# A change to a kernel

A Trainium2 kernel in raw Bass. Each change is traced through the code before it is run; then its result is given, and at the end why.

## The inputs

From the reference program:

~~~python
D_MODEL = 1024
BATCH = 1
SEQ = 256
DEPTH = 2
DEC_BATCH = 8
DEC_SEQ = 1
PAST_LEN = 2048
PAGE_SIZE = 128
N_EVEN = (DEPTH + 1) // 2
N_ODD = DEPTH // 2
ALPHA = (2 * DEPTH) ** 0.25
BETA = (8 * DEPTH) ** -0.25
LN_EPS = 1e-5
MIX_WIDTH = D_MODEL
A_HEADS = 4
A_DK = 128
A_DV = 128
A_WIDTH = A_HEADS * A_DV
A_CHUNK = 64
B_WIDTH = MIX_WIDTH - A_WIDTH
POOL_SIZES = (2, 4, 8, 16)
B_GROUPS = len(POOL_SIZES)
B_GW = B_WIDTH // B_GROUPS
POOL_CTX = max(POOL_SIZES) - 1
IN_A_WIDTH = 2 * A_HEADS * A_DK + 2 * A_WIDTH + B_WIDTH
C_HEADS = 16
C_KV_HEADS = 2
C_GROUP = C_HEADS // C_KV_HEADS
C_HD = 64
WINDOW = 128
C_SCALE = C_HD ** -0.5
IN_C_WIDTH = (C_HEADS + 2 * C_KV_HEADS) * C_HD
N_MEM = 256
M_HEADS = 4
M_HD = D_MODEL // M_HEADS
M_SCALE = M_HD ** -0.5
PEER_HEADS = 8
N_KEYS = 128
N_EXPERTS = N_KEYS * N_KEYS
PEER_DQ = 256
PEER_TOPK = 16
PEER_BLOCK = 128
kernel_name = 'hybrid_hgrn2_pool_swa_peer_step'
F32 = jnp.float32
~~~

The reference program's inputs, by name, type and shape:

~~~text
x_prompt: float32 [1, 256, 1024]
x_sample: float32 [8, 1, 1024]
mem_prompt: float32 [1, 256, 1024]
state_hgrn: float32 [1, 8, 4, 128, 128]
state_pool: float32 [1, 8, 15, 512]
cache_swa_k: float32 [1, 8, 128, 2, 64]
cache_swa_v: float32 [1, 8, 128, 2, 64]
cache_mem_k: float32 [2, 8, 256, 4, 256]
cache_mem_v: float32 [2, 8, 256, 4, 256]
w_in_a: float32 [1, 1024, 2560]
hgrn_gamma: float32 [2, 512]
hgrn_norm_g: float32 [1, 512]
pool_w: float32 [1, 4, 128, 128]
pool_scale: float32 [1, 512]
w_out_a: float32 [1, 1024, 1024]
w_in_c: float32 [1, 1024, 1280]
attn_sinks: float32 [1, 16]
w_out_c: float32 [1, 1024, 1024]
mem_wq: float32 [2, 1024, 1024]
mem_wkv: float32 [2, 1024, 2048]
mem_wo: float32 [2, 1024, 1024]
peer_wq: float32 [2, 1024, 2048]
peer_subkeys: float32 [2, 8, 2, 128, 128]
peer_u: float32 [2, 16384, 1024]
peer_v: float32 [2, 16384, 1024]
ln_g: float32 [2, 3, 1024]
ln_b: float32 [2, 3, 1024]
~~~

## The kernel

This version passes the check below. Parts that the changes do not touch are left out, as marked.

~~~python
from contextlib import ExitStack
import concourse.bass as bass
from concourse import mybir
F32 = mybir.dt.float32
F32R = mybir.dt.float32r
F16 = mybir.dt.float16
U32 = mybir.dt.uint32
ALU = mybir.AluOpType
ACT = mybir.ActivationFunctionType
AX = mybir.AxisListType.X
P = 128
D = 1024
# ... lines 13 to 17 left out
LAYERS = 2
# ... lines 19 to 22 left out
CHUNK = 64
LEVELS = tuple(1 << i for i in range(6))
# ... lines 25 to 32 left out
PH = 8
TOPK = 16
NKEYS = 128
# ... lines 36 to 46 left out
        step = Step(nc, io, top)
# ... lines 48 to 61 left out
class Step:
    def __init__(self, nc, io, top):
# ... lines 64 to 78 left out
        self.ps = top.enter_context(nc.psum_tensor("banks", [P, 8, 512], F32))
# ... lines 80 to 88 left out
        self.v_split = nc.alloc_semaphore("v_half_slab_split")
# ... lines 90 to 100 left out
        for layer in range(LAYERS):
# ... lines 102 to 126 left out
    def sem(self, name):
        s = self.nc.alloc_semaphore(name)
        self.layer_sems.append(s)
        return s
    def link(self, engine, name, instruction, wait=True):
        sem = {"vector": self.vector_done, "scalar": self.scalar_done, "gpsimd": self.gpsimd_done}[name]
        self.count[name] += 1
        instruction.then_inc(sem, 1)
        if wait:
            engine.wait_ge(sem, self.count[name])
# ... lines 137 to 139 left out
    def slot_free(self, sp, n):
# ... lines 141 to 145 left out
        else:
            sp.wait_ge(self.u_product if kind == "u" else self.v_split, 2 * (k + 1))
# ... lines 148 to 174 left out
    def load_values(self, sp, layer, b, part):
        sp.dma_start(self.cache[1][:, b], self.io["cache_v"][layer, b]).then_inc(self.values_loaded[part], 16)
# ... lines 177 to 204 left out
def slabs_split(step, pool, n, halves=(0,)):
    for g in halves:
        pool.wait_ge(step.slab_lo_ready[g], step.split_number[n] + 1)
def product(step, pe, n, bank, s_part=None, operand=None, width=T, between=None, s_from=0, s_ahead=None):
# ... lines 209 to 221 left out
        last = nc.tensor.matmul(out, wl[:, c, :], xh[:, c, :], start=False, stop=(c == DC - 1))
# ... lines 223 to 228 left out
MEAN_BANK, VAR_BANK = 6, 7
class Fold:
    def __init__(self, step, layer, which, count, room, split=0, chunks=0, operand=None, first_bank=3, mixed=(None, None)):
        self.operand, self.first_bank = operand or step.operand, first_bank
        self.mixed_written, self.ahead_split = mixed
        self.step, self.layer, self.which, self.count, self.split, self.chunks = step, layer, which, count, split, chunks
        self.base = step.used
        self.query = self.base + DC
        number_slabs(step, self.base, DC + count)
        self.tag = tag = f"{'mixer' if which == 0 else 'cross'}_{layer}"
        self.sub = layer * 3 + which
        part = lambda n, k: room[:, n * T:(n + k) * T]
        self.squares = part(0, DC).rearrange("p (c t) -> p c t", c=DC)
        self.total, self.square_sum, self.minus_mean = part(DC, 1), part(DC + 1, 1), part(DC + 2, 1)
        self.rstd_q = part(DC + 3, 1)
        self.columns = room[:, (DC + 4) * T:(DC + 4) * T + 2 * count].rearrange("p (k w) -> p k w", w=2)
        self.mixed_hi = step.sem(f"mixed_chunk_hi_ready_{tag}")
        self.mixed_lo = step.sem(f"mixed_chunk_split_{tag}")
        self.res = step.sem(f"residual_chunk_ready_{tag}")
        self.added = step.sem(f"residual_chunk_added_{tag}")
        self.scaled_hi = step.sem(f"scaled_chunk_hi_ready_{tag}")
        self.scaled_lo = step.sem(f"scaled_chunk_split_{tag}")
        self.mean = step.sem(f"mean_ready_{tag}")
        self.centred = step.sem(f"centred_chunk_ready_{tag}")
        self.squared = step.sem(f"squared_chunk_ready_{tag}")
        self.summed = step.sem(f"squares_added_{tag}")
        self.var = step.sem(f"variance_ready_{tag}")
        self.std = step.sem(f"deviation_ready_{tag}")
        self.rstd_ready = step.sem(f"reciprocal_ready_{tag}")
        self.cols = step.sem(f"query_scale_shift_columns_copied_{tag}")
        self.read = step.sem(f"query_chunk_read_{tag}")
        self.corrected = step.sem(f"query_chunk_corrected_{tag}")
        self.shifted = step.sem(f"query_chunk_shifted_{tag}")
# ... lines 262 to 267 left out
    def tensor(self, pe, late=None):
        step, nc = self.step, self.step.nc
        mean, var = step.ps[:, MEAN_BANK, 0:T], step.ps[:, VAR_BANK, 0:T]
# ... lines 271 to 281 left out
        for k in range(self.count):
            if k == 0 and self.first_bank < 3:
                pe.wait_ge(self.res, DC - 3 + self.first_bank - 1)
            if k >= QUERY_BANKS:
                pe.wait_ge(self.cols, k - QUERY_BANKS + 1)
# ... lines 287 to 289 left out
            if k == 1:
# ... lines 291 to 293 left out
                last.then_inc(self.var, 1)
    def scalar(self, act, result, scale, after, before_last=None):
        step, nc = self.step, self.step.nc
# ... lines 297 to 315 left out
        def columns(k):
            act.wait_ge(step.product_done, step.product_count(self.query + k))
            nc.scalar.activation(self.columns[:, k, :], step.ps[:, self.bank(k), T:TX], ACT.Copy,
                                 scale=scale).then_inc(self.cols, 1)
        def shift(k):
# ... lines 321 to 328 left out
        act.wait_ge(self.var, 1)
        nc.scalar.activation(step.rstd[:], step.ps[:, VAR_BANK, 0:T], ACT.Sqrt, bias=step.eps).then_inc(self.std, 1)
# ... lines 331 to 351 left out
    def vector(self, dve, result, scale, after, ready=None):
        step, nc = self.step, self.step.nc
# ... lines 354 to 371 left out
        for j in range(DC):
# ... lines 373 to 377 left out
            nc.vector.scalar_tensor_tensor(out=step.x[:, j, :], in0=step.x[:, j, :], scalar=ALPHA,
                                           in1=step.ps[:, j % 3, 0:T], op0=ALU.mult, op1=ALU.add).then_inc(self.res, 1)
# ... lines 380 to 387 left out
        dve.wait_ge(self.std, 1)
# ... lines 389 to 395 left out
        def correct(k):
            dve.wait_ge(self.cols, k + 1)
            nc.vector.tensor_tensor(result(k), step.ps[:, self.bank(k), 0:T], self.rstd_q, ALU.mult).then_inc(self.read, 1)
            dve.wait_ge(self.read, k + 1)
            nc.vector.scalar_tensor_tensor(out=result(k), in0=self.minus_mean, scalar=self.columns[:, k, 0:1],
                                           in1=result(k), op0=ALU.mult, op1=ALU.add).then_inc(self.corrected, 1)
# ... lines 402 to 414 left out
    def gpsimd(self, pool):
        step, nc = self.step, self.step.nc
        x = step.x
        for j in range(DC + self.count):
# ... lines 419 to 421 left out
            if 1 <= c < DC - 1:
# ... lines 423 to 425 left out
                nc.gpsimd.tensor_tensor(self.total, self.total if c >= 2 else x[:, 0, :], x[:, c, :],
                                        ALU.add).then_inc(self.added, 1)
# ... lines 428 to 431 left out
def attention_to_peer_query(step, layer, block):
    nc, io, ps = step.nc, step.io, step.ps
    L = f"_{layer}"
# ... lines 435 to 441 left out
    step.big = at("expert_activations", [P, NKEYS, T], 0)
# ... lines 443 to 455 left out
    nothing = lambda n: None
# ... lines 457 to 461 left out
    with ExitStack() as c1:
        room = step.squares[:].rearrange("p c t -> p (c t)")[:, 0:2 * D]
# ... lines 464 to 517 left out
        def _(pool):
# ... lines 519 to 525 left out
            for j in range(DC):
                pool.wait_ge(s_xn, j + 1)
                nc.gpsimd.tensor_scalar(step.x[:, j, :], step.x[:, j, :], step.ln[:, layer * 3, 0, j:j + 1],
                                        step.ln[:, layer * 3, 1, j:j + 1], ALU.mult, ALU.add).then_inc(s_xg, 1)
# ... lines 530 to 753 left out
class MemoryProducts:
    def __init__(self, step, layer, base, mem, bank):
        self.step, self.base, self.mem, self.bank_of = step, base, mem, bank
        self.values_T = None
        self.read = step.sem(f"memory_chunk_copied{layer}")
        self.copied = step.sem(f"memory_value_chunk_copied{layer}")
        self.turned = step.sem(f"memory_value_chunk_transposed{layer}")
# ... lines 761 to 776 left out
        step, nc = self.step, self.step.nc
# ... lines 778 to 785 left out
        step, nc = self.step, self.step.nc
# ... lines 787 to 790 left out
def hgrn_pool_mixer(step, layer):
    nc, io, ps = step.nc, step.io, step.ps
    H4 = HEADS_A
    NP, NS = H4 * TP, H4 * TS
    base = step.used
    with ExitStack() as ctx:
# ... lines 797 to 823 left out
        NB = 3
# ... lines 825 to 841 left out
        def difference(dve, i):
            if i >= NB:
                dve.wait_ge(s_pd, 2 + i - NB + 1)
            half = LEVELS[i]
# ... lines 846 to 869 left out
        with ExitStack() as c1, nc.Block("mixer_in", no_gpsimd_drain=True) as block:
# ... lines 871 to 996 left out
            def _(dve):
# ... lines 998 to 1013 left out
                def level_mask(i):
                    half = (LEVELS + (CHUNK,))[i]
                    halves = lambda ap: ap.rearrange("p (n two t) -> p n two t", two=2, t=half)
# ... lines 1017 to 1020 left out
                def decays(n):
                    if n == 0:
# ... lines 1023 to 1025 left out
                        nc.vector.tensor_scalar(kk[:], fg[:], -1.0, 1.0, ALU.mult, ALU.add).then_inc(s_kk, 1)
                        dve.wait_ge(s_ln, 1)
                    elif n <= H4:
                        cols = slice((n - 1) * TP, n * TP)
                        nc.vector.tensor_tensor_scan(cum[:, cols], smask[:], lf[:, cols], 0.0, ALU.mult, ALU.add).then_inc(s_b, 1)
# ... lines 1031 to 1066 left out
        base = step.used
        with ExitStack() as c1, nc.Block("mixer_attention", no_gpsimd_drain=True) as block:
            NL = len(LEVELS)
            att, part = lf[:, 0:NP], out_h[:, 0:NP]
# ... lines 1071 to 1073 left out
            sums = sb("sample_window_sums", [P, H4, TS], c1)
# ... lines 1075 to 1300 left out
            def _(pool):
# ... lines 1302 to 1322 left out
                for g in range(H4):
                    low(7 + g, (0, 1))
                    shift = 1 << g
# ... lines 1326 to 1329 left out
                    nc.gpsimd.tensor_tensor(dst[:, g - without:, first:], src[:, g - skipped:, first:],
                                            src[:, g - skipped:, first - shift:W - shift], ALU.add).then_inc(s_win, 1)
# ... lines 1332 to 1342 left out
            def _(dve):
                link = lambda ins, wait=True: step.link(dve, "vector", ins, wait)
                def masked(n, bank, mask):
# ... lines 1346 to 1352 left out
                    half = CHUNK if n == 1 else LEVELS[n - 2]
# ... lines 1354 to 1366 left out
                    nc.vector.tensor_tensor(later(att), later(att), later(part), ALU.add).then_inc(s_ad, 1)
# ... lines 1368 to 1431 left out
def window_mixer(step, layer, block):
    nc, io, ps = step.nc, step.io, step.ps
    base = step.used
    with ExitStack() as ctx:
# ... lines 1436 to 1449 left out
        PAIRS = TS * KV
# ... lines 1451 to 1503 left out
        base = step.used
        with ExitStack() as c1:
            NB = 3
# ... lines 1507 to 1661 left out
            def _(dve):
# ... lines 1663 to 1665 left out
                def head_scores(h):
# ... lines 1667 to 1670 left out
                    nc.vector.tensor_tensor(sc[:, b, :], ps[:, h % 2, 0:3 * P], step.masks, ALU.add).then_inc(s_mk, 1)
# ... lines 1672 to 1784 left out
    nc, io, ps = step.nc, step.io, step.ps
    L = f"_{layer}"
# ... lines 1787 to 1801 left out
        over, step.layer_sems = step.layer_sems, []
        peer_down(step, layer, block, big, rows, gates, ahead, read, gated, over)
PLAIN = 48
GROUP = 4
# ... lines 1806 to 1814 left out
def peer_up(step, layer, block, big, qT, scratch, query_part, row_index, row_gate, ahead):
    nc, io, ps = step.nc, step.io, step.ps
    L = f"_{layer}"
    base = step.used
# ... lines 1819 to 1830 left out
    NB = 3
# ... lines 1832 to 1835 left out
    with ExitStack() as c1:
# ... lines 1837 to 1847 left out
        cols = late[:, 0:NB * GROUP * P // 2].bitcast(F16).rearrange("p (b k n) -> p b k n", b=NB, k=GROUP)
# ... lines 1849 to 1883 left out
        def _(pool):
            def split(i, s, first=False):
                for g in range(2):
                    pool.wait_ge(s_hi, 2 * (SLOTS * i + s) + g + 1)
                    buf = (2 * s + g) % 4
                    part = first_hi if first and s < 2 else hi
# ... lines 1890 to 1899 left out
        def _(pe):
# ... lines 1901 to 1921 left out
            def up(i, s, first, late=None):
                if first and s < 2:
                    pe.wait_ge(query.cols, 11 + s)
# ... lines 1925 to 1931 left out
                part = first_hi if first and s < 2 else hi
# ... lines 1933 to 1984 left out
        def _(act):
# ... lines 1986 to 2007 left out
            def one_hot_columns(g):
                if g >= NB:
                    act.wait_ge(s_gp, g - NB + 1)
                for k in range(GROUP):
                    last = nc.scalar.activation(cols[:, g % NB, k, :], step.iota, ACT.Abs, scale=-1.0,
# ... lines 2013 to 2015 left out
                nc.scalar.activation(cols[:, g % NB], cols[:, g % NB], ACT.Relu, scale=-1.0,
# ... lines 2017 to 2048 left out
        def _(dve):
# ... lines 2050 to 2057 left out
            part = take(PH * TOPK, U32).rearrange("p (h n) -> p h n", h=PH)
            partf = take(PH * TOPK).rearrange("p (h n) -> p h n", h=PH)
            cand2 = rest.rearrange("p k n -> p (k n)").rearrange("p (h n) -> p h n", h=PH)
            def route(t, heads, score, chosen):
                NQ, H = 2 * heads, slice(0, heads)
# ... lines 2063 to 2080 left out
                link(nc.vector.tensor_tensor(cand[:, H].rearrange("p h (a b) -> p h a b", a=TOPK),
                                             v4[:, :, 0, :].unsqueeze(3).to_broadcast(shape),
                                             v4[:, :, 1, :].unsqueeze(2).to_broadcast(shape), ALU.add))
# ... lines 2084 to 2101 left out
                for half, (op, by) in enumerate(((ALU.logical_shift_right, 4), (ALU.bitwise_and, TOPK - 1))):
                    link(nc.vector.tensor_scalar(part[:, H], sel[:, H], by, None, op))
                    link(nc.vector.tensor_copy(partf[:, H], part[:, H]))
# ... lines 2105 to 2109 left out
                    link(nc.vector.tensor_tensor(e4, e4, idxf[:, H, half, :].unsqueeze(2).to_broadcast(shape), ALU.mult))
                    link(nc.vector.reduce_sum(chosen(half), eq, axis=AX))
                nc.vector.tensor_copy(partf[:, 0, 0:1], part[:, 0, 0:1]).then_inc(s_rt, 1)
# ... lines 2113 to 2140 left out
            def decoded_rows():
# ... lines 2142 to 2145 left out
                link(nc.vector.scalar_tensor_tensor(out=row_f[:, 0, :], in0=pick_s[:, 1, :], scalar=float(NKEYS), in1=pick_s[:, 0, :],
                                                    op0=ALU.mult, op1=ALU.add))
                link(nc.vector.scalar_tensor_tensor(out=row_f[:, 1, :], in0=pick_s[:, 0, :], scalar=float(NKEYS), in1=pick_s[:, 1, :],
                                                    op0=ALU.mult, op1=ALU.add))
                link(nc.vector.tensor_scalar(row_f[:, 1, :], row_f[:, 1, :], float(TS), token, ALU.mult, ALU.add))
                if layer:
                    link(nc.vector.tensor_scalar(row_f[:, 0, :], row_f[:, 0, :], float(layer * NKEYS * NKEYS), None, ALU.add))
                dve.wait_ge(s_w, 3)
                for r in range(2):
                    lanes, some = slice(64 * r, 64 * r + 64), slice(8 * r, 8 * r + 8)
                    nc.vector.tensor_copy(row_index[lanes], row_f[lanes, :, some])
                    nc.vector.tensor_copy(row_gate[lanes, :], pick_s[lanes, 2, some])
            def one_hots(g):
# ... lines 2159 to 2161 left out
                if g % 2 == 0:
                    nc.vector.tensor_tensor(cols[:, g % NB], iota.unsqueeze(1).to_broadcast(shape),
                                            selT[:, 1, g * GROUP:(g + 1) * GROUP].unsqueeze(2).to_broadcast(shape),
                                            ALU.is_equal)
                for k in range(GROUP):
                    token = slice(g * GROUP + k, g * GROUP + k + 1)
# ... lines 2168 to 2178 left out
            for n in range(PLAIN, NKEYS):
# ... lines 2180 to 2190 left out
                if n == NKEYS - 2:
                    dve.wait_ge(s_wh, 1)
                    nc.vector.tensor_tensor(wl[:], big[:, 0, 0:TP], wh[:].bitcast(F32), ALU.subtract)
                    for g in range(2):
                        dve.wait_ge(s_vh, g + 1)
                        nc.vector.tensor_tensor(first_v_lo[:, chunks_of(g), :], step.slab(v_slot)[:, chunks_of(g), :],
                                                hi[:, g].bitcast(F32), ALU.subtract).then_inc(step.v_split, 1)
# ... lines 2198 to 2205 left out
PAIRS = (PAIRS_END - PAIRS_FROM) // CYCLE
SINGLES = NKEYS - 2 * PAIRS
# ... lines 2208 to 2212 left out
def single(n):
    assert not in_pair(n)
    return n - sum(in_pair(m) for m in range(n))
# ... lines 2216 to 2224 left out
def peer_down(step, layer, block, big, row_index, row_gate, ahead, s_read, s_gated, over):
    nc, io, ps = step.nc, step.io, step.ps
    L = f"_{layer}"
    base = step.used
    vb = step.slabs[base][1]
    HALF = D // 2
    NG = TOPK // 2
    NB = 4
    room = step.squares[:].rearrange("p c t -> p (c t)")
    dense = room[:, 0:NKEYS * TS]
    own = room[:, 1536:1536 + NG * 32].rearrange("p (j n) -> p j n", n=32)
    hidden = room[:, 1808:1808 + NG]
    token_of = room[:, 1816:1816 + TS]
    group_of = room[:, 1824:1824 + TS]
    small = lambda t: (room[:, 2048 + 20 * t:2060 + 20 * t], room[:, 2060 + 20 * t:2062 + 20 * t],
                       room[:, 2062 + 20 * t:2063 + 20 * t], room[:, 2063 + 20 * t:2064 + 20 * t])
    flat = big[:].rearrange("p n t -> p (n t)")
    z = [flat[:, 0:D], flat[:, D:2 * D], flat[0:TS, 2 * D:3 * D]]
    FREED = -(-3 * D // T)
    TOKENS_AT = (13, 16, 19, 21, 23, 25)
    norm = TokenNorm(step, layer, z, small, base + SINGLES if layer + 1 < LAYERS else None)
    with ExitStack() as c1:
        got_at = (nc.sbuf_base + 31) // 32 * 32
        got = step.sb("gathered_rows" + L, [P, NB, D], ctx=c1)
        first_hi = ahead[2][:, 0:2].rearrange("p b c m -> p (b c m)")
        first_lo = ahead[3][:].rearrange("p c m -> p (c m)")
        w_at = (nc.sbuf_base + 31) // 32 * 32
        wh = step.sb("w_hi" + L, [P, 2, TP], F32R, ctx=c1)
        wl = step.sb("w_lo" + L, [P, 2, TP], F32R, ctx=c1)
        v_at = step.operand_at + (w_at - step.operand_at) % SAME_PLACE
        assert v_at + 2 * 4 * HALF * 4 <= step.operand_end
        hi, lo = (nc.alloc_sbuf_tensor_at(f"v_{name}" + L, [P, 4, HALF], F32R, offset=v_at + k * 4 * HALF * 4)
                  for k, name in enumerate(("hi", "lo")))
        third_at = step.x_at + (w_at - step.x_at) % SAME_PLACE
        assert third_at + 4 * HALF * 4 <= step.x_at + DC * T * 4
        third_hi, third_lo = (nc.alloc_sbuf_tensor_at(f"third_v_{name}" + L, [P, 2, HALF], F32R, offset=third_at + k * 2 * HALF * 4)
                              for k, name in enumerate(("hi", "lo")))
        flat2 = lambda part: part.rearrange("p b f -> p (b f)")
        v_hi_of = lambda k: third_hi[:] if buffer_of(k) == 2 else hi[:, 2 * buffer_of(k):2 * buffer_of(k) + 2, :]
        v_lo_of = lambda k: third_lo[:] if buffer_of(k) == 2 else lo[:, 2 * buffer_of(k):2 * buffer_of(k) + 2, :]
        w_hi_of = lambda k: ahead[0][:] if buffer_of(k) == 2 else wh[:, buffer_of(k), :]
        w_lo_of = lambda k: ahead[1][:] if buffer_of(k) == 2 else wl[:, buffer_of(k), :]
# ... lines 2267 to 2270 left out
        assert low_at + PER_PAIR * HALF * 4 <= got_at + NB * D * 4
        pair_lo = nc.alloc_sbuf_tensor_at("pair_v_lo" + L, [P, PER_PAIR, HALF], F32R, offset=low_at)
        pair_sum = nc.alloc_sbuf_tensor_at("pair_v_sums" + L, [P, PER_PAIR, HALF], F32, offset=low_at)
        big_at = step.attention_at
        high_at = big_at + 3 * D * 4
        high_at += (parts_at - high_at) % SAME_PLACE
        pair_hi = nc.alloc_sbuf_tensor_at("pair_v_hi" + L, [P, PER_PAIR, HALF], F32R, offset=high_at)
        pair_v = nc.alloc_sbuf_tensor_at("pair_v" + L, [P, 2, D], F32, offset=high_at + PER_PAIR * HALF * 4)
        PASSED = -(-(high_at + PER_PAIR * HALF * 4 + 2 * D * 4 - big_at) // (4 * T))
# ... lines 2280 to 2294 left out
        s_wl = step.sem("w_lo_ready" + L)
# ... lines 2296 to 2316 left out
        def _(sp):
            def refill(n):
                k = single(n)
                sp.wait_ge(step.v_split, 2 * (vb + k + 1 - SLOTS))
                sp.dma_start(step.ring[:, k % SLOTS, :], io["v"][layer * P + n]).then_inc(step.slab_ready[k % SLOTS], 16)
            def pair_load(pair):
# ... lines 2323 to 2326 left out
                else:
                    sp.wait_ge(s_wl, PASSED - 1)
# ... lines 2329 to 2340 left out
            step.loaded = base + SINGLES
            step.load_until(sp, base + SINGLES + SLOTS)
            norm.sync(sp)
        @block.gpsimd
        def _(pool):
            pool.wait_ge(step.v_split, 2 * vb + 2)
# ... lines 2347 to 2367 left out
            norm.gpsimd(pool, pair_sems)
        @block.scalar
        def _(act):
            def high(n):
                step.wait_slab(act, base + n)
                for g in range(2):
                    if n >= 2:
                        act.wait_ge(s_y, 2 * n + g - 3)
                    if g:
                        nc.scalar.activation(w_hi_of(n), big[:, n, 0:TP], ACT.Copy).then_inc(s_wh, 1)
                    nc.scalar.activation(v_hi_of(n)[:, g, :], step.ring[:, n % SLOTS, g * HALF:(g + 1) * HALF],
                                         ACT.Copy).then_inc(s_hi, 1)
            def whole_high(n):
                k = single(n)
# ... lines 2382 to 2384 left out
                nc.scalar.activation(flat2(v_hi_of(k)), step.ring[:, k % SLOTS, :], ACT.Copy).then_inc(s_hi, 2)
                nc.scalar.activation(w_hi_of(k), big[:, n, 0:TP], ACT.Copy).then_inc(s_wh, 1)
# ... lines 2387 to 2393 left out
            def first_half_high(pair):
                act.wait_ge(s_pl[0], 16 * (pair + 1))
                used(pair, 1)
                nc.scalar.activation(pair_hi[:, 4, :], pair_v[:, 0, 0:HALF], ACT.Copy).then_inc(s_pvh, 1)
# ... lines 2398 to 2411 left out
            for n in range(1, MIXED_FROM):
# ... lines 2413 to 2421 left out
                if n == SUM_FROM:
                    act.wait_ge(s_val, NG // NB)
                    for g in range(2):
                        nc.scalar.activation(got[:, 0, g * HALF:(g + 1) * HALF], ps[:, 6 + g, :], ACT.Copy).then_inc(s_part, 1)
                for r in range(6):
                    if n == TOKENS_AT[r] + 1:
                        t, g, a, b = token_round(r)
                        act.wait_ge(s_xt, r + 1)
                        act.wait_ge(s_wl, FREED - 1)
                        nc.scalar.activation(z[t][:, g * HALF:(g + 1) * HALF], ps[0:b - a, 5, :], ACT.Copy,
                                             scale=ALPHA).then_inc(s_xc, 1)
                if n == DECODED_STD_AT:
                    act.wait_ge(s_var, 1)
                    stats, mv, std, shift = small(2)
                    nc.scalar.activation(std[0:TS], mv[0:TS, 1:2], ACT.Sqrt, bias=step.eps[0:TS]).then_inc(s_std, 1)
            act.wait_ge(s_ys, 1)
            act.wait_ge(s_wl, PASSED - 1)
# ... lines 2439 to 2455 left out
            norm.scalar(act)
        @block.vector
        def _(dve):
            def w_low(n):
                k = single(n)
                dve.wait_ge(s_wh, k)
                nc.vector.tensor_tensor(w_lo_of(k), big[:, n, 0:TP], w_hi_of(k).bitcast(F32), ALU.subtract).then_inc(s_wl, 1)
            def low(n):
                for g in range(2):
# ... lines 2465 to 2467 left out
                    nc.vector.tensor_tensor(v_lo_of(n)[:, g, :], step.ring[:, n % SLOTS, g * HALF:(g + 1) * HALF],
                                            v_hi_of(n)[:, g, :].bitcast(F32), ALU.subtract).then_inc(step.v_split, 1)
            def whole_low(n):
                k = single(n)
                w_low(n)
                dve.wait_ge(s_hi, 2 * k)
                nc.vector.tensor_tensor(flat2(v_lo_of(k)), step.ring[:, k % SLOTS, :], flat2(v_hi_of(k)).bitcast(F32),
                                        ALU.subtract).then_inc(step.v_split, 2)
# ... lines 2476 to 2478 left out
            def sums_of_two(pair):
# ... lines 2480 to 2482 left out
                halves = pair_v[:].rearrange("p s (g f) -> p (s g) f", g=2)
                nc.vector.tensor_tensor(pair_sum[:, 0:2, :], halves[:, 0:4:3, :], halves[:, 1:2, :].to_broadcast([P, 2, HALF]),
                                        ALU.add).then_inc(s_t13, 1)
            def w_sums(pair):
# ... lines 2487 to 2492 left out
                nc.vector.tensor_tensor(ws[:, 5, :], a11, ws[:, 4, :], ALU.add).then_inc(s_ws, 1)
                dve.wait_ge(s_ws, 4 * pair + 3)
                nc.vector.tensor_tensor(ws[:, 6, :], a12, ws[:, 5, :], ALU.subtract).then_inc(s_ws, 1)
            def sums_of_more(pair):
                dve.wait_ge(s_t13, pair + 1)
                used(pair, 6)
                nc.vector.tensor_tensor(pair_sum[:, 2, :], pair_sum[:, 1, :], pair_v[:, 0, 0:HALF], ALU.add).then_inc(s_t2, 1)
                dve.wait_ge(s_t2, pair + 1)
                used(pair, PER_PAIR)
                nc.vector.tensor_tensor(pair_sum[:, 3, :], pair_sum[:, 2, :], pair_v[:, 1, 0:HALF], ALU.add).then_inc(s_t4, 1)
# ... lines 2503 to 2510 left out
            for n in range(1, MIXED_FROM):
# ... lines 2512 to 2527 left out
                if n == SUM_FROM + 5:
# ... lines 2529 to 2531 left out
                    stats, mv, std, shift = (part[0:TS] for part in small(2))
                    for g in range(2):
                        half = z[2][:, g * HALF:(g + 1) * HALF]
                        link(nc.vector.tensor_tensor(half, half, ps[0:TS, (4, 6)[g], :], ALU.add))
                        last = nc.vector.bn_stats(stats[:, 6 * g:6 * g + 6], half)
                    link(last)
                    nc.vector.bn_aggr(mv, stats).then_inc(s_var, 1)
                if n == DECODED_NORM_AT:
                    dve.wait_ge(s_std, 1)
                    link(nc.vector.reciprocal(std, std))
                    nc.vector.tensor_scalar(z[2], z[2], mv[:, 0:1], std, ALU.subtract, ALU.mult).then_inc(norm.decoded, 1)
            two, more = slice(0, 2), slice(2, 4)
            for pair in range(PAIRS):
                n, m = MIXED_FROM + CYCLE * pair, PAIRS_FROM + CYCLE * pair
                whole_low(n)
                pair_v_low(pair, slice(4, 5), pair_v[:, 0, 0:HALF], 1)
# ... lines 2548 to 2551 left out
                pair_v_low(pair, slice(5, 7), pair_v[:, 1, :], 2)
                whole_low(n + 3)
                w_sums(pair)
                pair_w_low(pair, slice(0, 1), big[:, m, 0:P], 1)
                pair_w_low(pair, slice(1, 3), big[:, m + 1, 0:TP], 2)
                pair_v_low(pair, more, flat2(pair_sum[:, more, :]), 4)
                pair_v_low(pair, two, flat2(pair_sum[:, two, :]), 3)
                pair_w_low(pair, slice(3, PER_PAIR), flat2(ws[:, 3:PER_PAIR, :]), 3)
            def join():
# ... lines 2561 to 2563 left out
                def add(out, a, b, op, after=0):
# ... lines 2565 to 2570 left out
                left, right = slice(0, HALF), slice(HALF, D)
                dve.wait_ge(s_q1c, 1)
                made = add(both, q6, pair_sum[:, 2, :], ALU.subtract)
                add(z[0][:, left], z[0][:, left], q1, ALU.add)
                turned = add(z[1][:, left], z[1][:, left], q7, ALU.add)
                spread = add(first, both, q5, ALU.subtract, made)
                add(z[1][:, left], z[1][:, left], both, ALU.subtract, turned)
                rest = add(second, first, q7, ALU.subtract, spread)
                add(z[0][:, right], z[0][:, right], first, ALU.add)
                return add(z[1][:, right], z[1][:, right], second, ALU.add, rest)
# ... lines 2581 to 2585 left out
            norm.vector(dve)
        @block.tensor
        def _(pe):
            def down(n):
                k, first = single(n), n == 0
                if not first:
                    pe.wait_ge(s_wl, k)
                for g in range(2):
                    pe.wait_ge(step.v_split, 2 * (vb + k) + g + 1)
                    if first:
                        pe.wait_ge(s_read, NKEYS - 1 + g)
                        pe.wait_ge(s_gated, NKEYS - 1 + g - FIRST_GATED)
                        half = slice(g * HALF, (g + 1) * HALF)
                        v_hi, v_lo, w_hi, w_lo = first_hi[:, half], first_lo[:, half], ahead[0][:], ahead[1][:]
                    else:
                        v_hi, v_lo, w_hi, w_lo = v_hi_of(k)[:, g, :], v_lo_of(k)[:, g, :], w_hi_of(k), w_lo_of(k)
                    for t in range(2):
                        bank, ts = ps[:, 2 * t + g, :], slice(t * P, (t + 1) * P)
                        nc.tensor.matmul(bank, w_hi[:, ts], v_hi, start=first, stop=False)
                        nc.tensor.matmul(bank, w_lo[:, ts], v_hi, start=False, stop=False)
                        last = nc.tensor.matmul(bank, w_hi[:, ts], v_lo, start=False, stop=False)
                    last.then_inc(s_y, 1)
            def down_pair(pair):
                w_split = {"a11": 1, "a12": 2, "a22": 2, "s1": 3, "s2": 3, "s3": 3, "s4": 3}
                v_split = {"b11": 1, "b21": 2, "b22": 2, "t1": 4, "t3": 4, "t2": 3, "t4": 3}
                for w, v, k in PAIR_PRODUCTS:
                    pe.wait_ge(s_pwl, 3 * pair + w_split[w])
                    pe.wait_ge(s_pvl, 4 * pair + v_split[v])
# ... lines 2614 to 2618 left out
            def values(m):
                pe.wait_ge(s_own, 1)
                for g in range(2):
                    for q in range(NB):
                        if g == 0:
                            pe.wait_ge(s_got[q], 16 * (m + 1))
                        last = nc.tensor.matmul(ps[32 * q:32 * q + 32, 6 + g, :], own[:, NB * m + q, :],
                                                got[:, q, g * HALF:(g + 1) * HALF], start=(m == 0), stop=(m == NG // NB - 1))
                last.then_inc(s_val, 1)
            def add_groups():
                pe.wait_ge(s_part, 2)
                for g in range(2):
                    last = nc.tensor.matmul(ps[0:TS, (4, 6)[g], :], group_of, got[:, 0, g * HALF:(g + 1) * HALF],
# ... lines 2632 to 2642 left out
                if n in VALUES_AT:
                    values(VALUES_AT.index(n))
                if n == SUM_FROM + 1:
                    add_groups()
                if n in TOKENS_AT:
                    token_transposes(TOKENS_AT.index(n))
            pe.wait_ge(s_var, 1)
            for pair in range(PAIRS):
                down_pair(pair)
                for j in range(2, CYCLE):
                    down(PAIRS_FROM + CYCLE * pair + j)
# ... lines 2654 to 2672 stand in the diff
TOKEN_TILES = ((0, P), (P, TP), (TP, T))
class TokenNorm:
    FIRST_BANK = 4
    def __init__(self, step, layer, z, small, next_slab):
        self.step, self.layer, self.z, self.small, self.next_slab = step, layer, z, small, next_slab
        self.sub = layer * 3 + 2
        HALF = D // 2
        self.halves = [slice(g * HALF, (g + 1) * HALF) for g in range(2)]
        L = f"_{layer}"
        if next_slab is not None:
            number_slabs(step, next_slab, 2)
        self.tile_done = step.sem("down_tile_half_ready" + L)
        self.decoded = step.sem("decoded_output_normed" + L)
        self.sums = step.sem("residual_half_ready" + L)
        self.var = step.sem("token_variance_ready" + L)
        self.std = step.sem("token_deviation_ready" + L)
        self.shift = step.sem("token_shift_ready" + L)
        self.normed_a = step.sem("token_half_normed_scalar" + L)
        self.normed_v = step.sem("token_half_normed_vector" + L)
        self.turned = step.sem("normed_chunk_transposed" + L)
        self.xv = step.sem("x_chunk_ready_vector" + L)
        self.xa = step.sem("x_chunk_ready_scalar" + L)
        self.hi_a = step.sem("x_chunk_hi_ready_scalar" + L)
        self.hi_v = step.sem("x_chunk_hi_ready_vector" + L)
        self.lo_p = step.sem("x_chunk_lo_ready_gpsimd" + L)
        self.lo_v = step.sem("x_chunk_lo_ready_vector" + L)
# ... lines 2699 to 2702 left out
    def b(self, j):
        return self.step.ln[:, self.sub, 1, j:j + 1]
    def sync(self, sp):
        step = self.step
        if self.next_slab is None:
            for c in range(DC // 2):
                sp.wait_ge(self.xa, c + 1)
                sp.wait_ge(self.xv, c + 1)
                step.store(sp, step.io["y"][:, 2 * c:2 * c + 2, :], step.x[:, 2 * c:2 * c + 2, :])
    def vector(self, dve):
# ... lines 2713 to 2740 stand in the diff
                                ALU.mult).then_inc(self.normed_v, 1)
        def low(c):
            dve.wait_ge(self.hi_a, c + 1)
            nc.vector.tensor_tensor(xl[:, 2 * c + 1, :], step.x[:, 2 * c + 1, :], xh[:, 2 * c + 1, :].bitcast(F32),
                                    ALU.subtract).then_inc(self.lo_v, 1)
        for c in range(DC // 2):
            j = 2 * c + 1
            dve.wait_ge(self.turned, j + 1)
            nc.vector.tensor_scalar(step.x[:, j, :], self.bank(j), self.g(j), self.b(j), ALU.mult, ALU.add).then_inc(self.xv, 1)
            if self.next_slab is not None:
# ... lines 2751 to 2754 left out
        if self.next_slab is not None:
            low(DC // 2 - 1)
    def tensor(self, pe):
        step, nc, z = self.step, self.step.nc, self.z
        def decoded(chunks):
            for j in chunks:
                nc.tensor.transpose(self.bank(j)[:, TP:T], z[2][:, j * P:(j + 1) * P], step.ident[0:TS, 0:TS])
        def turn(t, chunks):
            for j in chunks:
                last = nc.tensor.transpose(self.bank(j)[:, t * P:(t + 1) * P], z[t][:, j * P:(j + 1) * P], step.ident)
                if t:
                    last.then_inc(self.turned, 1)
        low_half, high_half = range(HC), range(HC, DC)
        pe.wait_ge(self.decoded, 1)
        decoded(low_half)
        for r in range(KEEP_BUSY):
            nc.tensor.transpose(step.ps[:, self.FIRST_BANK, 512 - P:512], step.ident, step.ident)
        pe.wait_ge(self.normed_a, 1)
        turn(0, low_half)
        pe.wait_ge(self.sums, 4)
        decoded(high_half)
        pe.wait_ge(self.normed_a, 2)
        turn(0, high_half)
        pe.wait_ge(self.normed_v, 1)
        turn(1, low_half)
        pe.wait_ge(self.normed_a, 3)
        turn(1, high_half)
        if self.next_slab is None:
            return
        n = self.next_slab
        k = step.split_number[n]
        xh, xl = step.operand
        wh, wl = step.slab_hi[:, (k + 1) % 2], step.ring_lo[:, n % SLOTS]
# ... lines 2788 to 2799 left out
    def scalar(self, act):
        step, nc, z = self.step, self.step.nc, self.z
        xh, xl = step.operand
        def deviation(t):
            stats, mv, std, shift = self.small(t)
            act.wait_ge(self.var, t + 1)
            nc.scalar.activation(std, mv[:, 1:2], ACT.Sqrt, bias=step.eps).then_inc(self.std, 1)
        def normed(t, halves):
            stats, mv, std, shift = self.small(t)
            act.wait_ge(self.shift, t + 1)
            for g in halves:
                half = z[t][:, self.halves[g]]
                nc.scalar.activation(half, half, ACT.Identity, scale=std, bias=shift).then_inc(self.normed_a, 1)
        nc.scalar.preload_act_table(ACT.Sqrt)
        if self.next_slab is not None:
            split_high(step, act, self.next_slab)
            split_high(step, act, self.next_slab + 1)
# ... lines 2817 to 2820 left out
        for c in range(DC // 2):
# ... lines 2822 to 2824 left out
            if self.next_slab is not None:
                act.wait_ge(self.xv, c + 1)
                nc.scalar.activation(xh[:, j + 1, :], step.x[:, j + 1, :], ACT.Copy).then_inc(self.hi_a, 1)
    def gpsimd(self, pool, passed):
        step, nc = self.step, self.step.nc
        xh, xl = step.operand
        if self.next_slab is None:
            return
        split_low(step, pool, self.next_slab, (0, 1))
        split_low(step, pool, self.next_slab + 1, (0, 1))
        pool.wait_ge(self.sums, 1)
# ... lines 2836 to 2842 left out
_OUTS = {
# ... lines 2844 to 2848 left out
    "mem_k_out": (LAYERS, P, DC, NMEM), "mem_v_out": (LAYERS, P, NMEM // P, D),
}
def _constants():
# ... lines 2852 to 2856 left out
    c[:, C_MEAN:C_MEAN + P] = 1 / D
# ... lines 2858 to 2872 left out
def kernel(**inputs):
# ... lines 2874 to 2879 left out
    def slabs(w):
        return w.reshape(DC, P, -1, P).transpose(2, 1, 0, 3).reshape(-1, P, D)
# ... lines 2882 to 2885 left out
    arrays["ln"] = np.stack([a["ln_g"], a["ln_b"]], 2).reshape(LAYERS * 3, 2, DC, P).transpose(3, 0, 1, 2)
# ... lines 2887 to 2896 left out
    part = [w[:, i * 512:(i + 1) * 512] for i in (0, 1, 3, 2, 4)]
    first = (part, [wc[:, :nq]] + dup)
    outs = (a["w_out_a"][0], a["w_out_c"][0])
    cols = []
    for layer in range(LAYERS):
        cols += [*first[layer], a["mem_wkv"][layer], outs[layer], a["mem_wq"][layer], a["mem_wo"][layer],
                 a["peer_wq"][layer]]
    arrays["proj"] = slabs(np.concatenate(cols, 1))
    arrays["u"] = a["peer_u"].reshape(LAYERS, P, P, DC, P).transpose(0, 2, 4, 3, 1).reshape(-1, P, D)
    arrays["v"] = a["peer_v"].reshape(LAYERS, P, P, D).transpose(0, 2, 1, 3).reshape(-1, P, D)
    arrays["subkeys"] = a["peer_subkeys"].transpose(0, 4, 1, 2, 3).reshape(LAYERS, P, -1)
    ckm = a["cache_mem_k"].reshape(LAYERS, TS, NMEM, DC, P)
    arrays["cache_k"] = ckm.transpose(0, 1, 4, 3, 2)
    arrays["cache_v"] = a["cache_mem_v"].reshape(LAYERS, TS, 2, P, D).transpose(0, 1, 3, 2, 4)
# ... lines 2911 to 2919 left out
    io = {k: nc.dram_tensor(f"in_{k}", v.shape, F32, kind="ExternalInput").ap() for k, v in arrays.items()}
    for k, shape in _OUTS.items():
        io[k] = nc.dram_tensor(f"out_{k}", shape, F32, kind="ExternalOutput").ap()
# ... lines 2923 to 2926 left out
    y = o["y"].transpose(2, 1, 0).reshape(T, D)
    return (
# ... lines 2929 to 2937 left out
        o["mem_k_out"].transpose(0, 3, 2, 1).reshape(LAYERS, 1, NMEM, MH, MHD),
        o["mem_v_out"].transpose(0, 2, 1, 3).reshape(LAYERS, 1, NMEM, MH, MHD),
    )
~~~

## The check

Each version is built for the chip and then run in the instruction-level simulator with its race detector on. The run must end, and the outputs must be finite and agree with the reference within bounds. A version can fail by a data race, a semaphore race, a deadlock, NaN or inf, wrong values, a read of memory that it has not written, or a refusal by the build. The simulator fills memory that was never written with NaN and refuses most reads of bytes that still belong to an earlier tile.

## Change 1, to the kernel above

~~~diff
--- before.py
+++ after.py
@@ -2654,19 +2654,18 @@
             for n in range(PAIRS_END, NKEYS - 2):
                 down(n)
             for t in range(2):
-                for n in (NKEYS - 2, NKEYS - 1):
-                    k = single(n)
-                    if t == 0:
-                        pe.wait_ge(s_wl, k)
-                        pe.wait_ge(step.v_split, 2 * (vb + k + 1))
-                    for g in range(2):
-                        bank, ts = ps[:, 2 * t + g, :], slice(t * P, (t + 1) * P)
+                for g in range(2):
+                    bank, ts = ps[:, 2 * t + g, :], slice(t * P, (t + 1) * P)
+                    for n in (NKEYS - 2, NKEYS - 1):
+                        k = single(n)
+                        if t == 0 and g == 0:
+                            pe.wait_ge(s_wl, k)
+                            pe.wait_ge(step.v_split, 2 * (vb + k + 1))
                         nc.tensor.matmul(bank, w_hi_of(k)[:, ts], v_hi_of(k)[:, g, :], start=False, stop=False)
                         nc.tensor.matmul(bank, w_lo_of(k)[:, ts], v_hi_of(k)[:, g, :], start=False, stop=False)
                         last = nc.tensor.matmul(bank, w_hi_of(k)[:, ts], v_lo_of(k)[:, g, :], start=False,
                                                 stop=(n == NKEYS - 1))
-                        if n == NKEYS - 1:
-                            last.then_inc(norm.tile_done, 1)
+                    last.then_inc(norm.tile_done, 1)
             norm.tensor(pe)
     step.used += SINGLES
 KEEP_BUSY = 14
@@ -2713,28 +2712,30 @@
         step, nc, z = self.step, self.step.nc, self.z
         xh, xl = step.operand
         link = lambda ins: step.link(dve, "vector", ins)
-        def residual(t):
-            for g in range(2):
-                dve.wait_ge(self.tile_done, 2 * t + g + 1)
-                half = z[t][:, self.halves[g]]
-                nc.vector.tensor_tensor(half, half, step.ps[:, 2 * t + g, :], ALU.add).then_inc(self.sums, 1)
-        def moments(t):
-            stats, mv, std, shift = self.small(t)
-            for g in range(2):
-                dve.wait_ge(self.sums, 2 * t + g + 1)
-                last = nc.vector.bn_stats(stats[:, 6 * g:6 * g + 6], z[t][:, self.halves[g]])
-            link(last)
-            nc.vector.bn_aggr(mv, stats).then_inc(self.var, 1)
+        def residual(t, g):
+            half = z[t][:, self.halves[g]]
+            dve.wait_ge(self.tile_done, 2 * t + g + 1)
+            nc.vector.tensor_tensor(half, half, step.ps[:, 2 * t + g, :], ALU.add).then_inc(self.sums, 1)
+        def statistics(t, g):
+            stats = self.small(t)[0]
+            dve.wait_ge(self.sums, 2 * t + g + 1)
+            last = nc.vector.bn_stats(stats[:, 6 * g:6 * g + 6], z[t][:, self.halves[g]])
+            if g:
+                link(last)
+                nc.vector.bn_aggr(self.small(t)[1], stats).then_inc(self.var, 1)
         def scale_and_shift(t):
             stats, mv, std, shift = self.small(t)
             dve.wait_ge(self.std, t + 1)
             link(nc.vector.reciprocal(std, std))
             nc.vector.tensor_scalar(shift, mv[:, 0:1], std, -1.0, ALU.mult, ALU.mult).then_inc(self.shift, 1)
-        residual(0)
-        moments(0)
-        residual(1)
+        for g in range(2):
+            residual(0, g)
+            statistics(0, g)
+        residual(1, 0)
+        statistics(1, 0)
         scale_and_shift(0)
-        moments(1)
+        residual(1, 1)
+        statistics(1, 1)
         scale_and_shift(1)
         stats, mv, std, shift = self.small(1)
         nc.vector.tensor_scalar(z[1][:, self.halves[0]], z[1][:, self.halves[0]], mv[:, 0:1], std, ALU.subtract,
~~~

### Trace

1. The diff, hunk by hunk.
- Hunk 1 (`peer_down`, tensor block, tail): the loops over `n` and `g` swap, so `g` is outer and `n` inner. The waits on `s_wl` and `step.v_split` now sit under `t == 0 and g == 0`. The increment of `norm.tile_done` moves out of the `n` loop. It touches banks `2*t+g` (0 to 3), `w_hi_of`, `w_lo_of`, `v_hi_of` and `v_lo_of` for `k = single(126)` and `single(127)`.
- Hunk 2 (`TokenNorm.vector`): `residual` and `moments` become per-half functions, and `scale_and_shift(0)` moves between the two halves of tile 1. It touches `z[0]`, `z[1]`, banks 0 to 3, `small(0)`, `small(1)`, the semaphores `tile_done`, `sums`, `var`, `std`, `shift`, and the `link` counter.

2. Waits in hunk 1. Call the two indices k1 = single(126) and k2 = single(127).
- t=0, g=0, n=126: wait `s_wl >= k1` and `v_split >= 2*(vb+k1+1)`, then three matmuls into bank 0.
- t=0, g=0, n=127: the same waits with k2, then three more into bank 0.
- t=0, g=1, and all of t=1: no waits.
Does g=1 read a half that is not yet split? The wait value `2 * (vb + k + 1)` covers both halves: `down` waits on `2 * (vb + k) + g + 1`, which equals it at g=1. Both slabs are fully waited for during the first `g` trip, and the PE queue passes those waits before it issues any later matmul. Values and their order (k1, then k2) are those of the old code.

3. Can the earlier position of the k2 wait deadlock? The old code issued six matmuls of k1 (g=0 and g=1) before it waited for k2. The new code issues three. A hang needs the producers of k2 to depend on a PE increment from the postponed k1, g=1 matmuls. In the old loop the only increment was `last.then_inc(norm.tile_done, 1)` under `n == NKEYS - 1`, so the k1 matmuls incremented nothing, and no `tile_done` increment preceded the k2 wait. The set of PE increments issued before the k2 wait is therefore identical in both versions.

4. Are k1 and k2 in distinct buffers? The new order reads k1 again at g=1 after the k2 wait. The old code already read k1 at t=1 after the k2 wait of t=0, and the slices read across the four (t, g) pairs are the same set. `buffer_of` is left out. The printed loops show that both slabs had to stay live together into t=1, and the span in which the two are read ends at the same instruction, the last matmul of t=1, g=1, n=127.

5. PSUM accumulation. Every matmul has `start=False`, so no written-bits are cleared. Per bank the order is k1 (hi·hi, lo·hi, hi·lo), then k2 (the same three), in both versions; only the interleaving between banks differs. `stop=(n == NKEYS - 1)` falls on the sixth matmul of each bank. The sums in each bank are formed in the same order, so the values do not move.

6. `tile_done` by hand. After the `n` loop, `last` is the third matmul of n=127. Counts: (0,0) gives 1, (0,1) gives 2, (1,0) gives 3, (1,1) gives 4. `residual(t, g)` waits on `2*t+g+1`: 1, 2, 3, 4. Does the increment on `last` cover the five matmuls before it? The Trainium skill, PSUM — Partial Sum Buffer, states that matmuls start and complete in program order, and that the increment must sit on the matmul itself, which it does. With a single producer in order, each value has one meaning.

7. Bank conflicts. With `tile_done` at 1 the vector engine reads bank 0 while PE writes bank 1, now for six matmuls; at 2 it reads bank 1 while PE writes bank 2; at 3 it reads bank 2 while PE writes bank 3. Bank 0 is never written again in this loop after count 1, since both `n` are finished for it. At 4 PE is in `norm.tensor`, with `FIRST_BANK = 4`; `self.bank(j)` is left out, and `high_half` stands behind `pe.wait_ge(self.sums, 4)`. `sums` reaches 4 only at `residual(1, 1)`, the last read of banks 0 to 3, as before.

8. Vector order by hand.
- `residual(0,0)`: wait `tile_done >= 1`, add, `sums` = 1. `statistics(0,0)`: wait `sums >= 1`, `bn_stats` into `stats[:, 0:6]`.
- `residual(0,1)`: wait 2, `sums` = 2. `statistics(0,1)`: wait `sums >= 2`, `bn_stats` into `stats[:, 6:12]`, `link`, `bn_aggr`, `var` = 1.
- `residual(1,0)`: wait 3, `sums` = 3. `statistics(1,0)`.
- `scale_and_shift(0)`: wait `std >= 1`, `shift` = 1.
- `residual(1,1)`: wait 4, `sums` = 4. `statistics(1,1)`, `var` = 2.
- `scale_and_shift(1)`: wait `std >= 2`, `shift` = 2.
Every `bn_stats` reads a half behind the `sums` count of its own add. Increments of `sums`, `var` and `shift` keep their meanings, and `link` is still called four times.

9. Does `bn_aggr` read `stats[:, 0:6]` without an order? The g=0 `bn_stats` carries no increment. The Trainium skill, VectorE: DVE Perf Modes, warns that a read right after a write on this engine is not safe, and measures that a semaphore or one intervening op removes the stale read. Here the add, the wait on `sums`, the second `bn_stats` and the `link(last)` wait stand between the write and `bn_aggr`. The old code had only the wait on `sums`, the second `bn_stats` and the link there, so the `link(last)` wait stands between the write and `bn_aggr` in both versions.

10. Can the earlier `scale_and_shift(0)` hang? It waits on `std >= 1`, from `deviation(0)`, which waits on `var >= 1`, already issued by `statistics(0,1)`. Ahead of it the scalar engine runs two `split_high` calls on layer 0; their bodies are left out. A cycle would need them to depend on `sums >= 4` or on something behind it. The printed gpsimd code runs `split_low` first and then waits only on `sums >= 1`. PE's uses of `next_slab` come after `normed_a`, which itself follows `deviation`, so the splits cannot depend on them in a program that ends. `tile_done` = 4 needs nothing from the vector engine's code in `TokenNorm.vector`.

11. Memory of the moved pieces. `small(0)` spans `room` columns 2048 to 2063 and `small(1)` spans 2068 to 2083, so `statistics(1,0)` (2068 to 2073) does not touch the `mv`, `std` or `shift` of tile 0. After `shift` = 1 the scalar engine rewrites `z[0]` while `residual(1,1)` writes `z[1][:, 512:1024]`: `flat[:, 0:D]` against `flat[:, D:2*D]`, disjoint. The vector reads of `z[0]` end before the `link` in `statistics(0,1)`, ahead of `shift`. Does `normed_a` now rise before bank 3 is read? It can, and PE then runs `turn(0, low_half)`, whose banks `decoded(low_half)` already writes before `sums` = 4, directly after the tail matmuls; `high_half` stays behind the `sums` wait.

12. Weighing. No new allocation, operand kind or semaphore appears. The riskiest new access is `turn(0, low_half)` running before `residual(1,1)` has read bank 3; the banks that need the residual reads finished are held by `pe.wait_ge(self.sums, 4)`. Next is the unguarded g=1 read of both slabs, closed by `pe.wait_ge(step.v_split, 2 * (vb + k + 1))`. The version is expected to pass.

Verdict before the run: it passes the check (chance of passing: 92 in 100).

### Result

The version passed the check. It also gave the right result on a Trainium2 chip.

## Why change 1 passed

A near version failed with a data race:

~~~text
PsumBankConflict: PSUM bank conflict (core 0): DVE READ(banks) and the earlier PE WRITE(banks) both use PSUM bank 3, partitions 0-31, and nothing orders them: the earlier instruction is PE instruction #7387 and engine DVE is only synchronized with PE instructions through #7381.
Prior Instruction I-14875 :  PE Matmult out=[dt.float32@banks_set+1792:[[4096, 128], [1, 256]]] in=[dt.float32r@third_v_lo_0_10768_set+768:[[1024, 128], [1, 256]], dt.float32r@first_w_hi_0_set+128:[[256, 128], [1, 128]]] start_tensor_calc=False stop_tensor_calc=True tile_size=(128, 128) tile_position=(0, 0)  update:S[down_piece_ready_0]++1
[cut]
~~~

From that version to this one (the hunks that bear on the fault; 3 others are left out):

~~~diff
--- before.py
+++ after.py
@@ -2655,16 +2654,17 @@
             for n in range(PAIRS_END, NKEYS - 2):
                 down(n)
-            for t, g, cols in norm.LAST_PIECES:
-                for n in (NKEYS - 2, NKEYS - 1):
-                    k = single(n)
-                    if t == 0 and g == 0:
-                        pe.wait_ge(s_wl, k)
-                        pe.wait_ge(step.v_split, 2 * (vb + k + 1))
-                    bank, ts = ps[:, 2 * t + g, cols], slice(t * P, (t + 1) * P)
-                    nc.tensor.matmul(bank, w_hi_of(k)[:, ts], v_hi_of(k)[:, g, cols], start=False, stop=False)
-                    nc.tensor.matmul(bank, w_lo_of(k)[:, ts], v_hi_of(k)[:, g, cols], start=False, stop=False)
-                    last = nc.tensor.matmul(bank, w_hi_of(k)[:, ts], v_lo_of(k)[:, g, cols], start=False,
-                                            stop=(n == NKEYS - 1 and cols.stop == HALF))
-                last.then_inc(norm.piece_done, 1)
+            for t in range(2):
+                for g in range(2):
+                    bank, ts = ps[:, 2 * t + g, :], slice(t * P, (t + 1) * P)
+                    for n in (NKEYS - 2, NKEYS - 1):
+                        k = single(n)
+                        if t == 0 and g == 0:
+                            pe.wait_ge(s_wl, k)
+                            pe.wait_ge(step.v_split, 2 * (vb + k + 1))
+                        nc.tensor.matmul(bank, w_hi_of(k)[:, ts], v_hi_of(k)[:, g, :], start=False, stop=False)
+                        nc.tensor.matmul(bank, w_lo_of(k)[:, ts], v_hi_of(k)[:, g, :], start=False, stop=False)
+                        last = nc.tensor.matmul(bank, w_hi_of(k)[:, ts], v_lo_of(k)[:, g, :], start=False,
+                                                stop=(n == NKEYS - 1))
+                    last.then_inc(norm.tile_done, 1)
             norm.tensor(pe)
     step.used += SINGLES
@@ -2673,9 +2673,5 @@
 class TokenNorm:
     FIRST_BANK = 4
-    LAST_PIECES = ((0, 0, slice(0, 512)), (0, 1, slice(0, 512)), (1, 0, slice(0, 512)), (1, 1, slice(0, 256)),
-                   (1, 1, slice(256, 512)))
-    STATS_WIDTH = (512, 256)
-    def __init__(self, step, layer, z, small, next_slab, piece_stats):
-        self.piece_stats = piece_stats
+    def __init__(self, step, layer, z, small, next_slab):
         self.step, self.layer, self.z, self.small, self.next_slab = step, layer, z, small, next_slab
         self.sub = layer * 3 + 2
@@ -2717,21 +2713,15 @@
         xh, xl = step.operand
         link = lambda ins: step.link(dve, "vector", ins)
-        HALF = D // 2
-        def residual(k):
-            t, g, cols = self.LAST_PIECES[k]
-            dve.wait_ge(self.piece_done, k + 1)
-            part = z[t][:, self.halves[g]][:, cols]
-            nc.vector.tensor_tensor(part, part, step.ps[:, 2 * t + g, cols], ALU.add).then_inc(self.sums, 1)
-        def statistics(k):
-            t, g, cols = self.LAST_PIECES[k]
-            dve.wait_ge(self.sums, k + 1)
-            width = self.STATS_WIDTH[t]
-            for a in range(HALF * g + cols.start, HALF * g + cols.stop, width):
-                j = a // width
-                last = nc.vector.bn_stats(self.piece_stats[t][:, 6 * j:6 * j + 6], z[t][:, a:a + width])
-            return last
-        def moments(t, last):
-            link(last)
-            nc.vector.bn_aggr(self.small(t)[1], self.piece_stats[t]).then_inc(self.var, 1)
+        def residual(t, g):
+            half = z[t][:, self.halves[g]]
+            dve.wait_ge(self.tile_done, 2 * t + g + 1)
+            nc.vector.tensor_tensor(half, half, step.ps[:, 2 * t + g, :], ALU.add).then_inc(self.sums, 1)
+        def statistics(t, g):
+            stats = self.small(t)[0]
+            dve.wait_ge(self.sums, 2 * t + g + 1)
+            last = nc.vector.bn_stats(stats[:, 6 * g:6 * g + 6], z[t][:, self.halves[g]])
+            if g:
+                link(last)
+                nc.vector.bn_aggr(self.small(t)[1], stats).then_inc(self.var, 1)
         def scale_and_shift(t):
             stats, mv, std, shift = self.small(t)
@@ -2739,15 +2729,12 @@
             link(nc.vector.reciprocal(std, std))
             nc.vector.tensor_scalar(shift, mv[:, 0:1], std, -1.0, ALU.mult, ALU.mult).then_inc(self.shift, 1)
-        residual(0)
-        statistics(0)
-        residual(1)
-        moments(0, statistics(1))
-        residual(2)
-        statistics(2)
+        for g in range(2):
+            residual(0, g)
+            statistics(0, g)
+        residual(1, 0)
+        statistics(1, 0)
         scale_and_shift(0)
-        residual(3)
-        statistics(3)
-        residual(4)
-        moments(1, statistics(4))
+        residual(1, 1)
+        statistics(1, 1)
         scale_and_shift(1)
         stats, mv, std, shift = self.small(1)
~~~

The exposed place is the read in `residual(t, g)` of `step.ps[:, 2 * t + g, :]` while the tensor engine is still running the tail matmuls. It holds because one count of `tile_done` equals one finished bank: `last.then_inc(norm.tile_done, 1)` sits on the sixth and final matmul into bank `2 * t + g`, the loop then leaves that bank, and `dve.wait_ge(self.tile_done, 2 * t + g + 1)` waits for that count. The Trainium skill, PSUM — Partial Sum Buffer, gives the rule: guard by bank and quadrant, not by address, since disjoint columns of one bank still collide; it also states that matmuls complete in program order.

The near version broke that equality. `LAST_PIECES` cuts bank 3 into `slice(0, 256)` and `slice(256, 512)`, and `residual(3)` waits for `piece_done` at 4 only. The message names the write: `banks_set+1792` is 3·512+256, 256 columns, with the increment of `down_piece_ready_0`, PE #7387. The vector engine is synchronized through #7381, six matmuls earlier, the end of the first piece. The read is cut from the message; in the diff, the vector read of bank 3 that waits only for the first piece is `residual(3)`, on columns 0 to 255. By the skill page this raises `PSUM_COLLISION` on a chip when the two accesses overlap in time; no chip run of that version is shown.

The trace in hindsight. Steps 6 and 7 decided it: counts 1 to 4 each close a whole bank, so the vector read and the tensor writes fall in different banks.

The count in step 8, "`link` is still called four times", holds for the changed lines: two calls in `statistics` (in `moments` before the change) and two in `scale_and_shift`.

Steps 4 (`buffer_of`), 7 and 11 (`self.bank(j)`) and 10 (`split_high`) rested on left-out lines. The pass settles them for the checker: no conflict from `turn(0, low_half)` ahead of `residual(1, 1)`, no hang from the earlier `scale_and_shift(0)`. Step 12 ranked that access above the bank hand-off that the near version broke.

To carry over. When a matmul loop is reordered or split so that another engine can start reading PSUM earlier, check that each semaphore count the reader waits on follows the last matmul into that whole bank and quadrant that does not itself wait for the read, not merely into the columns it reads.
